# Moving the activation transposes of the q/k heads, the mixer output and the second-norm input from TensorE/PSUM to 32x32 block transposes on VectorE

A Trainium2 kernel in Tile, reviewed for correctness before it was run.

## The reference

~~~python
import math
import jax
import jax.numpy as jnp
from jax import lax
import numpy as np
D_MODEL = 2048
BATCH = 1
SEQ = 256
DEPTH = 1
A_HEADS = 4
A_QK_DIM = 256
A_V_DIM = 512
A_CONV = 4
CHUNK = 128
B_HEADS = 8
B_HEAD_DIM = 128
Q_BLOCK = 128
D_FF = 5632
FFN_CONV = 3
EPS = 1e-6
A_QK = A_HEADS * A_QK_DIM
A_V = A_HEADS * A_V_DIM
B_QK = B_HEADS * 2 * B_HEAD_DIM
B_V = B_HEADS * 2 * B_HEAD_DIM
SPLIT_SIZES = (2 * A_QK, A_V, A_V, 2 * A_HEADS, B_QK, B_QK, B_V, D_MODEL, D_MODEL)
P_IN = sum(SPLIT_SIZES)
kernel_name = 'hybrid_mlstm_diffattn_convffn'
def rmsnorm(x, g):
    xf = x.astype(jnp.float32)
    y = xf * lax.rsqrt(jnp.mean(xf * xf, axis=-1, keepdims=True) + EPS)
    return (y * g.astype(jnp.float32)).astype(x.dtype)
def causal_dwconv(x, w, b):
    k_w = w.shape[0]
    s = x.shape[1]
    xp = jnp.pad(x, ((0, 0), (k_w - 1, 0), (0, 0)))
    y = b + xp[:, 0:s, :] * w[0]
    for j in range(1, k_w):
        y = y + xp[:, j:j + s, :] * w[j]
    return y
def alibi_slopes(n):
    return jnp.asarray(2.0 ** (-8.0 * np.arange(1, n + 1) / n), dtype=jnp.float32)
def mlstm_chunkwise(q, k, v, i_pre, f_pre):
    bsz, nh, s, dk = q.shape
    dv = v.shape[-1]
    nc = s // CHUNK
    def to_chunks(a):
        a = a.reshape((bsz, nh, nc, CHUNK) + a.shape[3:])
        return jnp.moveaxis(a, 2, 0)
    logf = jax.nn.log_sigmoid(f_pre)
    logi = i_pre
    tril = jnp.tril(jnp.ones((CHUNK, CHUNK), dtype=bool))
    def step(carry, inp):
        c_st, n_st, m_st = carry
        qc, kc, vc, li, lf = inp
        b = jnp.cumsum(lf, axis=-1)
        dmat = jnp.where(tril, b[..., :, None] - b[..., None, :] + li[..., None, :], -jnp.inf)
        inter = b + m_st[..., None]
        m_t = jnp.maximum(jnp.max(dmat, axis=-1), inter)
        w_in = jnp.exp(dmat - m_t[..., None])
        g_inter = jnp.exp(inter - m_t)
        p = jnp.einsum('bhtd,bhsd->bhts', qc, kc) * w_in
        num = jnp.einsum('bhts,bhsv->bhtv', p, vc) + g_inter[..., None] * jnp.einsum('bhtd,bhdv->bhtv', qc, c_st)
        den = jnp.sum(p, axis=-1) + g_inter * jnp.einsum('bhtd,bhd->bht', qc, n_st)
        h = num / jnp.maximum(jnp.abs(den), jnp.exp(-m_t))[..., None]
        b_last = b[..., -1]
        ws = b_last[..., None] - b + li
        m_new = jnp.maximum(b_last + m_st, jnp.max(ws, axis=-1))
        decay = jnp.exp(b_last + m_st - m_new)
        ws = jnp.exp(ws - m_new[..., None])
        c_new = decay[..., None, None] * c_st + jnp.einsum('bhs,bhsd,bhsv->bhdv', ws, kc, vc)
        n_new = decay[..., None] * n_st + jnp.einsum('bhs,bhsd->bhd', ws, kc)
        return (c_new, n_new, m_new), h
    init = (jnp.zeros((bsz, nh, dk, dv), jnp.float32),
            jnp.zeros((bsz, nh, dk), jnp.float32),
            jnp.zeros((bsz, nh), jnp.float32))
    _, h = lax.scan(step, init, (to_chunks(q), to_chunks(k), to_chunks(v), to_chunks(logi), to_chunks(logf)))
    h = jnp.moveaxis(h, 0, 2)
    return h.reshape(bsz, nh, s, dv)
def diff_attention(q, k, v, lam, lam_init, subln_g):
    bsz, nh, s = q.shape[:3]
    nb = s // Q_BLOCK
    slopes = alibi_slopes(nh)[:, None, None, None]
    pos = jnp.arange(s)
    scale = B_HEAD_DIM ** -0.5
    qb = jnp.moveaxis(q.reshape(bsz, nh, nb, Q_BLOCK, 2, B_HEAD_DIM), 2, 0)
    def block(args):
        qblk, i = args
        t = i * Q_BLOCK + jnp.arange(Q_BLOCK)
        dist = t[:, None] - pos[None, :]
        logits = jnp.einsum('bhqcd,bhkcd->bhcqk', qblk, k) * scale - slopes * dist.astype(jnp.float32)
        logits = jnp.where(dist >= 0, logits, -jnp.inf)
        p = jax.nn.softmax(logits, axis=-1)
        a = p[:, :, 0] - lam * p[:, :, 1]
        return jnp.einsum('bhqk,bhkv->bhqv', a, v)
    o = lax.map(block, (qb, jnp.arange(nb)))
    o = rmsnorm(o, subln_g) * (1.0 - lam_init)
    o = jnp.transpose(o, (1, 0, 3, 2, 4))
    return o.reshape(bsz, s, nh * 2 * B_HEAD_DIM)
def setup_inputs(seed: int = 0) -> dict:
    key = jax.random.key(seed)
    ks = jax.random.split(key, 20)
    f32 = jnp.float32
    nrm = lambda kk, shape: jax.random.normal(kk, shape, dtype=f32)
    x = nrm(ks[0], (BATCH, SEQ, D_MODEL))
    norm1_g = 1.0 + 0.02 * nrm(ks[1], (DEPTH, D_MODEL))
    w_in = nrm(ks[2], (DEPTH, D_MODEL, P_IN)) * D_MODEL ** -0.5
    i_bias = 0.1 * nrm(ks[3], (DEPTH, A_HEADS))
    f_bias = jnp.linspace(3.0, 6.0, A_HEADS, dtype=f32)[None, :] + 0.1 * nrm(ks[4], (DEPTH, A_HEADS))
    if_bias = jnp.concatenate([i_bias, f_bias], axis=-1)
    qk_conv_w = nrm(ks[5], (DEPTH, A_CONV, 2 * A_QK)) * A_CONV ** -0.5
    qk_conv_b = 0.02 * nrm(ks[6], (DEPTH, 2 * A_QK))
    mlstm_norm_g = 1.0 + 0.02 * nrm(ks[7], (DEPTH, A_V))
    q_norm_g = 1.0 + 0.02 * nrm(ks[8], (DEPTH, B_HEAD_DIM))
    k_norm_g = 1.0 + 0.02 * nrm(ks[9], (DEPTH, B_HEAD_DIM))
    diff_lambda = 0.1 * nrm(ks[10], (DEPTH, 4, B_HEAD_DIM))
    subln_g = 1.0 + 0.02 * nrm(ks[11], (DEPTH, 2 * B_HEAD_DIM))
    w_out = nrm(ks[12], (DEPTH, D_MODEL, D_MODEL)) * D_MODEL ** -0.5
    norm2_g = 1.0 + 0.02 * nrm(ks[13], (DEPTH, D_MODEL))
    w_up = nrm(ks[14], (DEPTH, D_MODEL, 2 * D_FF)) * D_MODEL ** -0.5
    ffn_conv_w = nrm(ks[15], (DEPTH, FFN_CONV, 2 * D_FF)) * FFN_CONV ** -0.5
    ffn_conv_b = 0.02 * nrm(ks[16], (DEPTH, 2 * D_FF))
    w_down = nrm(ks[17], (DEPTH, D_FF, D_MODEL)) * D_FF ** -0.5
    return {'x': x, 'norm1_g': norm1_g, 'w_in': w_in, 'if_bias': if_bias,
            'qk_conv_w': qk_conv_w, 'qk_conv_b': qk_conv_b, 'mlstm_norm_g': mlstm_norm_g,
            'q_norm_g': q_norm_g, 'k_norm_g': k_norm_g, 'diff_lambda': diff_lambda,
            'subln_g': subln_g, 'w_out': w_out, 'norm2_g': norm2_g, 'w_up': w_up,
            'ffn_conv_w': ffn_conv_w, 'ffn_conv_b': ffn_conv_b, 'w_down': w_down}
def reference(x, norm1_g, w_in, if_bias, qk_conv_w, qk_conv_b, mlstm_norm_g, q_norm_g, k_norm_g,
              diff_lambda, subln_g, w_out, norm2_g, w_up, ffn_conv_w, ffn_conv_b, w_down):
    f32 = jnp.float32
    bsz, s, _ = x.shape
    split_idx = np.cumsum(SPLIT_SIZES)[:-1].tolist()
    for l in range(DEPTH):
        h = rmsnorm(x, norm1_g[l])
        proj = h @ w_in[l]
        a_qk, a_v, a_o, a_if, b_q, b_k, b_v, g_a, g_b = jnp.split(proj, split_idx, axis=-1)
        qk = jax.nn.silu(causal_dwconv(a_qk, qk_conv_w[l], qk_conv_b[l]))
        a_q, a_k = jnp.split(qk, 2, axis=-1)
        q_m = a_q.reshape(bsz, s, A_HEADS, A_QK_DIM).transpose(0, 2, 1, 3).astype(f32) * (A_QK_DIM ** -0.5)
        k_m = a_k.reshape(bsz, s, A_HEADS, A_QK_DIM).transpose(0, 2, 1, 3).astype(f32)
        v_m = a_v.reshape(bsz, s, A_HEADS, A_V_DIM).transpose(0, 2, 1, 3).astype(f32)
        gates = (a_if + if_bias[l]).astype(f32).reshape(bsz, s, 2, A_HEADS)
        i_pre = gates[:, :, 0].transpose(0, 2, 1)
        f_pre = gates[:, :, 1].transpose(0, 2, 1)
        h_m = mlstm_chunkwise(q_m, k_m, v_m, i_pre, f_pre)
        h_m = rmsnorm(h_m, mlstm_norm_g[l].reshape(A_HEADS, 1, A_V_DIM))
        h_m = h_m.transpose(0, 2, 1, 3).reshape(bsz, s, A_V)
        y_a = jax.nn.sigmoid(a_o) * h_m.astype(x.dtype)
        q_d = rmsnorm(b_q.reshape(bsz, s, B_HEADS, 2, B_HEAD_DIM).astype(f32), q_norm_g[l]).transpose(0, 2, 1, 3, 4)
        k_d = rmsnorm(b_k.reshape(bsz, s, B_HEADS, 2, B_HEAD_DIM).astype(f32), k_norm_g[l]).transpose(0, 2, 1, 3, 4)
        v_d = b_v.reshape(bsz, s, B_HEADS, 2 * B_HEAD_DIM).transpose(0, 2, 1, 3).astype(f32)
        lam_init = 0.8 - 0.6 * math.exp(-0.3 * l)
        lp = diff_lambda[l].astype(f32)
        lam = jnp.exp(jnp.sum(lp[0] * lp[1])) - jnp.exp(jnp.sum(lp[2] * lp[3])) + lam_init
        y_b = diff_attention(q_d, k_d, v_d, lam, lam_init, subln_g[l]).astype(x.dtype)
        y = jax.nn.sigmoid(g_a) * y_a + jax.nn.sigmoid(g_b) * y_b
        x = x + y @ w_out[l]
        h = rmsnorm(x, norm2_g[l])
        u = causal_dwconv(h @ w_up[l], ffn_conv_w[l], ffn_conv_b[l])
        u_g, u_v = jnp.split(u, 2, axis=-1)
        x = x + (jax.nn.silu(u_g) * u_v) @ w_down[l]
    return x
_drawn_inputs = setup_inputs
def setup_inputs(seed=0):
    import zlib
    import numpy as np
    out = dict(_drawn_inputs(seed))
    spreads = {}
    factors = {'norm1_g': 2.955,
     'qk_conv_b': 51.916,
     'mlstm_norm_g': 83.138,
     'q_norm_g': 5.984,
     'k_norm_g': 5.604,
     'subln_g': 63.884,
     'norm2_g': 12.2,
     'ffn_conv_b': 12.498}
    for name, (base, spread) in spreads.items():
        noise = np.random.default_rng([zlib.crc32(name.encode()), seed]).standard_normal(out[name].shape)
        drawn = base * np.exp(spread * noise) if base else spread * noise
        out[name] = jnp.asarray(drawn.astype(out[name].dtype))
    for name, factor in factors.items():
        out[name] = (out[name] * factor).astype(out[name].dtype)
    return out
~~~

## The kernel before

This version passed the check below.

~~~python
import math
from contextlib import ExitStack
import numpy as np
import concourse.bass as bass
import concourse.tile as tile
from concourse import mybir
from concourse._compat import with_exitstack
from concourse.masks import make_identity
F32 = mybir.dt.float32
F32R = mybir.dt.float32r
AF = mybir.ActivationFunctionType
ALU = mybir.AluOpType
AX = mybir.AxisListType
P = 128
S = 256
DM = 2048
KT = DM // P
DFF = 5632
NFT = DFF // P
EPS = 1e-6
AH, AQK, AV = 4, 256, 512
BH, BD = 8, 128
O_AV = 2 * AH * AQK
O_AO = O_AV + AH * AV
O_IF = O_AO + AH * AV
O_BQ = O_IF + 2 * AH
O_BK = O_BQ + BH * 2 * BD
O_BV = O_BK + BH * 2 * BD
O_GA = O_BV + BH * 2 * BD
O_GB = O_GA + DM
LAM_INIT = 0.8 - 0.6 * math.exp(0.0)
BIG = 1e30
AHEAD = 100
class Slots:
    def __init__(self):
        self.now = 0
        self.todo = {}
    def after(self, n, fn):
        self.todo.setdefault(self.now + n, []).append(fn)
    def tick(self):
        self.now += 1
        for fn in self.todo.pop(self.now, []):
            fn()
    def flush(self):
        while self.todo:
            self.tick()
@with_exitstack
def block_kernel(ctx: ExitStack, tc, x, xT, w_in, ifb, qkw, mg, qg, kg, dl, sg, w_out,
                 g1, g2, w_up, fw, w_down, out):
    nc = tc.nc
    ctx.enter_context(tc.manual_schedule(engines={mybir.EngineType.PE}))
    const = ctx.enter_context(tc.tile_pool(name="const", bufs=1))
    wp = ctx.enter_context(tc.tile_pool(name="wp", bufs=1))
    xp = ctx.enter_context(tc.tile_pool(name="xp", bufs=1))
    psum = ctx.enter_context(tc.tile_pool(name="psum", bufs=4, space=bass.MemoryType.PSUM))
    slots = Slots()
    def acc():
        return psum.tile([P, 512], F32, tag="acc", name="acc")
    def side():
        return psum.tile([P, 512], F32, tag="side", name="side")
    def load_chunk(dmas, ahead=AHEAD):
        with tc.high_priority(offset=ahead):
            raw = wp.tile([P, 2048], F32, tag="raw", name="raw", bufs=3)
            for view, src in dmas(raw):
                nc.sync.dma_start(view, src)
            parts = []
            for i in range(2):
                hi = wp.tile([P, 1024], F32R, tag="whi", name="whi", bufs=4)
                lo = wp.tile([P, 1024], F32R, tag="wlo", name="wlo", bufs=4)
                r = raw[:, i * 1024:(i + 1) * 1024]
                nc.scalar.copy(hi, r)
                nc.vector.tensor_tensor(lo, r, hi.bitcast(F32), ALU.subtract)
                parts += [(hi[:, n * 512:(n + 1) * 512], lo[:, n * 512:(n + 1) * 512]) for n in range(2)]
        return parts
    def col_chunk(w, c, col, ahead=AHEAD):
        def dmas(raw):
            yield (raw.rearrange("p (k n) -> p k n", n=512),
                   w[c * 512:(c + 1) * 512, col:col + 512].rearrange("(k p) n -> p k n", p=P))
        return load_chunk(dmas, ahead)
    def t_block(w, col, ah, al):
        ps = [acc(), acc()]
        for c in range(4):
            parts = col_chunk(w, c, col)
            for i in range(2):
                for k in (2 * i, 2 * i + 1):
                    whi, wlo = parts[k]
                    first, last = c == 0 and k == 0, c == 3 and k == 3
                    for t in range(2):
                        tok = slice(t * P, (t + 1) * P)
                        nc.tensor.matmul(ps[t], ah[c][:, k, tok], whi, start=first, stop=False)
                        nc.tensor.matmul(ps[t], ah[c][:, k, tok], wlo, start=False, stop=False)
                        nc.tensor.matmul(ps[t], al[c][:, k, tok], whi, start=False, stop=last)
                slots.tick()
        return ps
    def f_group(load, ah, al, ps=None, chunks=range(4)):
        ps = ps or [acc(), acc()]
        for c in chunks:
            parts = load(c)
            for i in range(2):
                for k in (2 * i, 2 * i + 1):
                    first, last = c == 0 and k == 0, c == 3 and k == 3
                    for f in range(4):
                        o = ps[f // 2][:, (f % 2) * S:(f % 2 + 1) * S]
                        whi, wlo = (t[:, f * P:(f + 1) * P] for t in parts[k])
                        st = first and f % 2 == 0
                        kw = dict(skip_group_check=True)
                        nc.tensor.matmul(o, whi, ah[c][:, k, :], start=st, stop=False, **kw)
                        nc.tensor.matmul(o, whi, al[c][:, k, :], start=False, stop=False, **kw)
                        nc.tensor.matmul(o, wlo, ah[c][:, k, :], start=False, stop=last, **kw)
                slots.tick()
        return ps
    def xtiles(c):
        both = xp.tile([P, 4, 2, S], F32R, tag=f"x{c}", name=f"x{c}")
        return both[:, :, 0], both[:, :, 1], both
    def split_scaled(hi, lo, src, scale):
        nc.scalar.activation(hi, src, AF.Copy, scale=scale)
        nc.vector.scalar_tensor_tensor(lo, src, scale, hi.bitcast(F32), ALU.mult, ALU.subtract)
    warm = const.tile([P, 1], F32, name="warm")
    nc.vector.memset(warm, 0.0)
    nc.scalar.copy(warm, warm)
    g1c = const.tile([P, KT], F32, name="g1c")
    nc.scalar.dma_start(g1c, g1)
    hh, hl = [], []
    p0 = ExitStack()
    start = p0.enter_context(tc.tile_pool(name="start", bufs=1))
    def first_load(c):
        hi, lo, _ = xtiles(c)
        hh.append(hi)
        hl.append(lo)
        def scaled(k, src):
            split_scaled(hi[:, k], lo[:, k], src, g1c[:, 4 * c + k:4 * c + k + 1])
        if c > 1:
            raw = start.tile([P, 4, S], F32, name=f"xr{c}")
            nc.sync.dma_start(raw, xT[c * 512:(c + 1) * 512].rearrange("(k p) n -> p k n", p=P))
            for k in range(4):
                scaled(k, raw[:, k])
            return col_chunk(w_in, c, 0, 0)
        parts = []
        for k in range(4):
            row = slice((4 * c + k) * P, (4 * c + k + 1) * P)
            wr = start.tile([P, 512], F32, name=f"wr{c}{k}")
            nc.sync.dma_start(wr, w_in[row, :512])
            xr = start.tile([P, S], F32, name=f"xr{c}{k}")
            nc.sync.dma_start(xr, xT[row])
            whi = start.tile([P, 512], F32R, name=f"wh{c}{k}")
            wlo = start.tile([P, 512], F32R, name=f"wl{c}{k}")
            nc.scalar.copy(whi, wr)
            scaled(k, xr)
            nc.vector.tensor_tensor(wlo, wr, whi.bitcast(F32), ALU.subtract)
            parts.append((whi, wlo))
        return parts
    ps0 = f_group(first_load, hh, hl)
    ident = const.tile([P, P], F32, name="ident")
    make_identity(nc, ident)
    ones = const.tile([P, P], F32, name="ones")
    nc.vector.memset(ones, 1.0)
    mhalf = const.tile([P, 16], F32, name="mhalf")
    nc.vector.memset(mhalf, -0.5)
    def load_const(name, shape, src):
        t = const.tile(shape, F32, name=name)
        nc.sync.dma_start(t, src)
        return t
    qkwc = load_const("qkwc", [P, KT, 5], qkw)
    fwc = load_const("fwc", [P, 2 * NFT, 4], fw)
    g2c = load_const("g2c", [P, KT], g2)
    qgc = load_const("qgc", [P, 1], qg)
    kgc = load_const("kgc", [P, 1], kg)
    ib = load_const("ib", [AH, 2], ifb)
    sgb = load_const("sgb", [P, 2 * BD], sg.partition_broadcast(P))
    nc.vector.tensor_scalar_mul(sgb, sgb, 1.0 - LAM_INIT)
    def rstd(out_, ss, n, count):
        nc.vector.tensor_scalar(out_, ss, 1.0 / count, EPS, ALU.mult, ALU.add)
        nc.gpsimd.tensor_tensor(out_, out_, mhalf[:, :n], ALU.pow)
    def row_norm(ssq, name):
        rs = const.tile([P, 2], F32, name=name)
        nc.vector.tensor_reduce(rs, ssq, AX.X, ALU.add)
        rstd(rs, rs, 2, DM)
        rsb = const.tile([P, S], F32, name="rsb")
        def spread():
            ps = side()
            for t in range(2):
                diag = const.tile([P, P], F32, name=f"diag{t}")
                nc.vector.tensor_scalar_mul(diag, ident, rs[:, t:t + 1])
                nc.tensor.matmul(ps[:, t * P:(t + 1) * P], ones, diag, start=True, stop=True)
            nc.vector.tensor_copy(rsb, ps[:, :S])
        return rs, rsb, spread
    sel = start.tile([AH, AH, P], F32, name="sel")
    nc.gpsimd.memset(sel, 0.0)
    nc.gpsimd.affine_select(sel, sel, pattern=[[-1, AH], [0, P]], compare_op=ALU.not_equal,
                            fill=1.0, base=0, channel_multiplier=1)
    cmask = start.tile([P, P], F32, name="cmask")
    nc.gpsimd.memset(cmask, 0.0)
    nc.gpsimd.affine_select(cmask, cmask, pattern=[[1, P]], compare_op=ALU.is_ge,
                            fill=BIG, base=0, channel_multiplier=-1)
    selr = const.tile([AH, AH, P], F32R, name="selr")
    nc.scalar.copy(selr, sel)
    cmr = const.tile([P, 2, P], F32R, name="cmr")
    nc.scalar.copy(cmr, cmask.unsqueeze(1).broadcast_to([P, 2, P]))
    identr = const.tile([P, P], F32R, name="identr")
    nc.scalar.copy(identr, ident)
    ifr = const.tile([P, KT, 36], F32, name="ifr")
    nc.gpsimd.memset(ifr, 0.0)
    for n in range(2):
        nc.sync.dma_start(ifr[:, :, 32 * n:32 * n + AH],
                          w_in[:, O_IF + n * AH:O_IF + (n + 1) * AH].rearrange("(k p) n -> p k n", p=P))
    xs = start.tile([P, 2, DM], F32, name="xs")
    ssx = const.tile([P, 2, 4], F32, name="ssx")
    ps2 = None
    for t in range(2):
        ps2 = f_group(lambda c: col_chunk(w_in, c, 2 * 512), hh, hl, ps2, [t])
        nc.sync.dma_start(xs[:, t], x[t * P:(t + 1) * P])
        for n in range(4):
            junk = start.tile([P, 512], F32, tag="junk", name="junk", bufs=2)
            nc.scalar.activation(junk, xs[:, t, n * 512:(n + 1) * 512], AF.Square,
                                 accum_out=ssx[:, t, n:n + 1])
    rs1, rsb1, spread1 = row_norm(ssx, "rs1")
    dlb = start.tile([P, 4, BD], F32, name="dlb")
    nc.sync.dma_start(dlb, dl.partition_broadcast(P))
    dpr = start.tile([P, 2, BD], F32, name="dpr")
    nc.vector.tensor_tensor(dpr[:, 0], dlb[:, 0], dlb[:, 1], ALU.mult)
    nc.vector.tensor_tensor(dpr[:, 1], dlb[:, 2], dlb[:, 3], ALU.mult)
    lsum = const.tile([P, 2], F32, name="lsum")
    nc.vector.tensor_reduce(lsum, dpr, AX.X, ALU.add)
    nc.scalar.activation(lsum, lsum, AF.Exp)
    nlam = const.tile([P, 1], F32, name="nlam")
    nc.vector.tensor_tensor(nlam, lsum[:, 1:2], lsum[:, 0:1], ALU.subtract)
    nc.vector.tensor_scalar_add(nlam, nlam, -LAM_INIT)
    p0.close()
    p1, p3 = ExitStack(), ExitStack()
    py = p3.enter_context(tc.tile_pool(name="py", bufs=1, side="right"))
    pa = p1.enter_context(tc.tile_pool(name="pa", bufs=1))
    dist = const.tile([P, S], F32, name="dist")
    nc.gpsimd.iota(dist, pattern=[[1, S]], base=-P, channel_multiplier=-1,
                   allow_small_or_imprecise_dtypes=True)
    nc.gpsimd.affine_select(dist, dist, pattern=[[-1, S]], compare_op=ALU.is_ge,
                            fill=-BIG, base=P, channel_multiplier=1)
    tus = [const.tile([P, 2, 3 + S], F32, name=f"tu{i}") for i in range(3)]
    for t in tus:
        nc.gpsimd.memset(t[:, :, 0:3], 0.0)
    n_tu = [0]
    def next_tu():
        n_tu[0] += 1
        return tus[n_tu[0] % 3]
    def conv(pool, src, rsb, w, ft, taps):
        tu = next_tu()
        nc.vector.tensor_tensor(tu[:, :, 3:], src, rsb.unsqueeze(1).broadcast_to([P, 2, S]), ALU.mult)
        cv = pool.tile([P, 2, S], F32, tag="cv", name="cv", bufs=4)
        for f in range(2):
            wf = w[:, ft[f]]
            nc.scalar.activation(cv[:, f], tu[:, f, 3:], AF.Identity,
                                 scale=wf[:, taps - 1:taps], bias=wf[:, taps:taps + 1])
            for d in range(1, taps):
                j = taps - 1 - d
                nc.vector.scalar_tensor_tensor(cv[:, f], tu[:, f, 3 - d:3 - d + S], wf[:, j:j + 1],
                                               cv[:, f], ALU.mult, ALU.add)
        return cv
    qk = {}
    def heads(g, ps):
        for b in range(2):
            ft = [4 * g + 2 * b, 4 * g + 2 * b + 1]
            cv = conv(pa, ps[b].rearrange("p (f s) -> p f s", f=2), rsb1, qkwc, ft, 4)
            o = pa.tile([P, 2, S], F32, tag=f"qk{g // 2}{b}", name="qk", bufs=1)
            nc.scalar.activation(o, cv, AF.Silu)
            qk[2 * g + b] = o
    def qk_group(g):
        heads(g, f_group(lambda c: col_chunk(w_in, c, g * 512), hh, hl))
    gate = {}
    def gates():
        ws = []
        for n, tag in enumerate(("qT", "kT")):
            w = pa.tile([P, KT // 2, 100], F32R, tag=tag, name="ifw")
            r = ifr[:, n * KT // 2:(n + 1) * KT // 2]
            nc.scalar.copy(w[:, :, :36], r)
            nc.vector.tensor_tensor(w[:, :, 64:], r, w[:, :, :36].bitcast(F32), ALU.subtract)
            nc.scalar.copy(w[:, :, 36:64], r[:, :, 4:32])
            ws.append(w)
        def rows():
            ps = side()
            for k in range(KT):
                a, b = hh[k // 4][:, k % 4], hl[k // 4][:, k % 4]
                w = ws[k // 8][:, k % 8]
                nc.tensor.matmul(ps[:100, :S], w, a, start=k == 0, stop=k == KT - 1, skip_group_check=True)
                nc.tensor.matmul(ps[:36, :S], w[:, :36], b, start=False, stop=k == KT - 1, skip_group_check=True)
            rows4 = pa.tile([AH, 4, S], F32, tag="qn", name="rows4")
            li, f, e, lf = (rows4[:, n] for n in range(4))
            for n, r in enumerate((li, f)):
                nc.scalar.copy(r, ps[64 + 32 * n:64 + 32 * n + AH, :S])
                nc.vector.tensor_tensor(r, ps[32 * n:32 * n + AH, :S], r, ALU.add)
                nc.vector.tensor_tensor(r, r, rsb1[:AH], ALU.mult)
                nc.vector.tensor_scalar_add(r, r, ib[:, n:n + 1])
            nc.scalar.activation(e, f, AF.Abs)
            nc.scalar.activation(e, e, AF.Exp, scale=-1.0)
            nc.scalar.activation(e, e, AF.Ln, bias=1.0)
            nc.vector.scalar_tensor_tensor(lf, f, 0.0, e, ALU.min, ALU.subtract)
            rows3 = pa.tile([AH, 2 * S + S + P], F32, tag="yb", name="rows3")
            b, nm, a = rows3[:, :S], rows3[:, S:2 * S], rows3[:, 2 * S:]
            mx = pa.tile([AH, S + P], F32, tag="gb", name="mx", bufs=1)
            for c in range(2):
                cs = slice(c * P, (c + 1) * P)
                nc.vector.tensor_tensor_scan(b[:, cs], ones[:AH, :], lf[:, cs], 0.0, ALU.mult, ALU.add)
            nc.vector.tensor_tensor(a[:, :S], li, b, ALU.subtract)
            nc.vector.tensor_scalar_add(a[:, S:], a[:, :P], b[:, P - 1:P])
            nc.vector.tensor_tensor_scan(mx[:, :P], a[:, :P], a[:, :P], 0.0, ALU.max, ALU.max)
            m1 = pa.tile([AH, 1], F32, name="m1")
            nc.vector.tensor_tensor(m1, b[:, P - 1:P], mx[:, P - 1:P], ALU.add)
            nc.vector.tensor_tensor_scan(mx[:, P:S], a[:, P:S], a[:, P:S], m1, ALU.max, ALU.max)
            nc.vector.scalar_tensor_tensor(nm, b, -1.0, mx[:, :S], ALU.mult, ALU.subtract)
            nc.vector.tensor_scalar_min(nm, nm, 88.0)
            nc.vector.tensor_copy(mx[:, S:], mx[:, P:S])
            mh = pa.tile([AH, S + P], F32R, name="mh")
            nc.scalar.copy(mh, mx)
            ml = pa.tile([AH, S + P], F32R, name="ml")
            nc.vector.tensor_tensor(ml, mx, mh.bitcast(F32), ALU.subtract)
            gate["mx"] = mh, ml
            def cols():
                pc = side()
                for n, src in enumerate((a[:, :P], a[:, P:S], a[:, S:], nm[:, :P], nm[:, P:])):
                    nc.tensor.transpose(pc[:, n * AH:(n + 1) * AH], src, ident[:AH, :AH])
                ac = pa.tile([P, 3, AH], F32, name="ac")
                em = pa.tile([P, 2, AH], F32, name="em")
                nc.vector.tensor_copy(ac, pc[:, :3 * AH].rearrange("p (n h) -> p n h", h=AH))
                nc.scalar.activation(em, pc[:, 3 * AH:5 * AH].rearrange("p (n h) -> p n h", h=AH), AF.Exp)
                gate["ac"], gate["em"] = ac, em
            slots.after(8, cols)
        slots.after(4, rows)
    def mlstm(j, v, hm):
        gb = pa.tile([P, AV], F32, tag="gb", name="gb", bufs=1)
        nc.gpsimd.dma_start(gb, mg[:, j * AV:(j + 1) * AV].partition_broadcast(P))
        q, k = qk[j], qk[AH + j]
        pm, pq = side(), side()
        kw = dict(skip_group_check=True)
        for n, mx in enumerate(gate["mx"]):
            nc.tensor.matmul(pm[:, :3 * P], selr[:, j], mx, start=n == 0, stop=False, **kw)
        nc.tensor.matmul(pm[:, :S], identr, cmr.rearrange("p n s -> p (n s)"), start=False, stop=True, **kw)
        first = pq.rearrange("p (n s) -> p n s", s=S)[:, :, :P]
        for d in range(2):
            nc.tensor.matmul(first, k[:, d, :P], q[:, d], start=d == 0, stop=False, **kw)
            nc.tensor.matmul(pq[:, P:S], k[:, d, P:], q[:, d, P:], start=False, stop=d == 1, **kw)
        w = pa.tile([P, 3 * P], F32, tag="wt", name="wt", bufs=1)
        ac = gate["ac"]
        for n in range(3):
            nc.scalar.activation(w[:, n * P:(n + 1) * P], pm[:, n * P:(n + 1) * P], AF.Exp,
                                 scale=-1.0, bias=ac[:, n, j:j + 1])
        pt = pa.tile([P, 3 * P], F32, tag="ptm", name="ptm", bufs=1)
        nc.vector.scalar_tensor_tensor(pt, pq[:, :3 * P], AQK ** -0.5, w, ALU.mult, ALU.mult)
        pth = pa.tile([P, 3 * P], F32R, tag="wt", name="pth", bufs=1)
        nc.scalar.copy(pth, pt)
        ptl = pa.tile([P, 3 * P], F32R, tag="sq", name="ptl", bufs=1)
        nc.vector.tensor_tensor(ptl, pt, pth.bitcast(F32), ALU.subtract)
        vh, vl = v
        def values(t):
            def go():
                pv, pd = side(), side()
                blocks = [(0, 0)] if t == 0 else [(2, 0), (1, 1)]
                for n, (blk, c) in enumerate(blocks):
                    hi, lo = (a[:, blk * P:(blk + 1) * P] for a in (pth, ptl))
                    f, l = n == 0, n == len(blocks) - 1
                    nc.tensor.matmul(pd[:, 0:1], pt[:, blk * P:(blk + 1) * P], ones[:, 0:1], start=f, stop=l)
                    nc.tensor.matmul(pv, hi, vh[:, c], start=f, stop=False)
                    nc.tensor.matmul(pv, hi, vl[:, c], start=False, stop=False)
                    nc.tensor.matmul(pv, lo, vh[:, c], start=False, stop=l)
                r = pa.tile([P, 4], F32, tag="mr", name="mr", bufs=2)
                nc.scalar.activation(r[:, 0:1], pd[:, 0:1], AF.Abs)
                nc.vector.tensor_tensor(r[:, 0:1], r[:, 0:1], gate["em"][:, t, j:j + 1], ALU.max)
                nc.vector.reciprocal(r[:, 1:2], r[:, 0:1])
                sq = py.tile([P, 512], F32, tag="yh3", name="sq", bufs=1)
                nc.scalar.activation(sq, pv, AF.Square, scale=r[:, 1:2], accum_out=r[:, 2:3])
                rstd(r[:, 3:4], r[:, 2:3], 1, AV)
                nc.vector.tensor_tensor(r[:, 3:4], r[:, 3:4], r[:, 1:2], ALU.mult)
                nc.vector.scalar_tensor_tensor(hm[:, t], pv, r[:, 3:4], gb, ALU.mult, ALU.mult)
            return go
        slots.after(2, values(0))
        slots.after(3, values(1))
    def qk_norm(ps, gain, dst, wait):
        st = pa.tile([P, 2, 4], F32, tag="st", name="st", bufs=2)
        for t in range(2):
            sq = pa.tile([P, 512], F32, tag="sq", name="sq", bufs=1)
            nc.scalar.activation(sq, ps[t], AF.Square, scale=rs1[:, t:t + 1])
            nc.vector.tensor_reduce(st[:, t], sq.rearrange("p (g d) -> p g d", d=BD), AX.X, ALU.add)
        rstd(st.rearrange("p t g -> p (t g)"), st.rearrange("p t g -> p (t g)"), 8, BD)
        qn = pa.tile([P, 2, 4, BD], F32, tag="qn", name="qn", bufs=1)
        for t in range(2):
            nc.vector.tensor_scalar_mul(st[:, t], st[:, t], rs1[:, t:t + 1])
            nc.vector.tensor_tensor(qn[:, t], ps[t].rearrange("p (g d) -> p g d", d=BD),
                                    st[:, t].unsqueeze(2).broadcast_to([P, 4, BD]), ALU.mult)
        def turn():
            for t in range(2):
                pt = side()
                for g in range(4):
                    nc.tensor.transpose(pt[:, g * P:(g + 1) * P], qn[:, t, g], ident)
                nc.scalar.activation(dst[:, :, t * P:(t + 1) * P],
                                     pt.rearrange("p (g s) -> p g s", s=P), AF.Copy, scale=gain[:, 0:1])
        slots.after(wait, turn)
    scale = BD ** -0.5
    def attention(h, hl_, t, qT, kT, v, yb):
        ns = (t + 1) * P
        slope = 2.0 ** (-8.0 * (h + 1) / BH)
        def logits():
            ps = side()
            sv = ps[:, :2 * ns].rearrange("p (c s) -> p c s", c=2)
            for c in range(2):
                g = 2 * hl_ + c
                nc.tensor.matmul(sv[:, c], qT[:, g, t * P:(t + 1) * P], kT[:, g, :ns], start=True, stop=True)
            lg = pa.tile([P, 2, ns], F32, tag="L", name="lg", bufs=1)
            nc.vector.scalar_tensor_tensor(lg, dist[:, S - ns:].unsqueeze(1).broadcast_to([P, 2, ns]),
                                           slope / scale, sv, ALU.mult, ALU.add)
            m = pa.tile([P, 6], F32, tag="am", name="am", bufs=3)
            nc.vector.tensor_reduce(m[:, 0:2], lg, AX.X, ALU.max)
            nc.vector.tensor_scalar_mul(m[:, 0:2], m[:, 0:2], -scale)
            pw = pa.tile([P, 2, ns], F32, tag="pw", name="pw", bufs=2)
            for c in range(2):
                nc.scalar.activation(pw[:, c], lg[:, c], AF.Exp, scale=scale, bias=m[:, c:c + 1],
                                     accum_out=m[:, 2 + c:3 + c])
            nc.vector.reciprocal(m[:, 4:6], m[:, 2:4])
            nc.vector.tensor_scalar_mul(m[:, 5:6], m[:, 5:6], nlam[:, 0:1])
            nc.vector.tensor_scalar_mul(pw[:, 0], pw[:, 0], m[:, 4:5])
            nc.vector.scalar_tensor_tensor(pw[:, 0], pw[:, 1], m[:, 5:6], pw[:, 0], ALU.mult, ALU.add)
            def turn():
                pt = side()
                for n in range(t + 1):
                    nc.tensor.transpose(pt[:, n * P:(n + 1) * P], pw[:, 0, n * P:(n + 1) * P], ident)
                at = [pa.tile([P, ns], F32R, tag=tag, name=tag, bufs=2) for tag in ("ath", "atl")]
                nc.scalar.copy(at[0], pt[:, :ns])
                nc.vector.tensor_tensor(at[1], pt[:, :ns], at[0].bitcast(F32), ALU.subtract)
                def values():
                    po = side()
                    for n in range(t + 1):
                        ah, al = (a[:, n * P:(n + 1) * P] for a in at)
                        vh, vl = (a[:, n, hl_ * 2 * BD:(hl_ + 1) * 2 * BD] for a in v)
                        nc.tensor.matmul(po[:, :2 * BD], ah, vh, start=n == 0, stop=False)
                        nc.tensor.matmul(po[:, :2 * BD], ah, vl, start=False, stop=False)
                        nc.tensor.matmul(po[:, :2 * BD], al, vh, start=False, stop=n == t)
                    r = pa.tile([P, 2], F32, tag="ar", name="ar", bufs=2)
                    sq = pa.tile([P, 512], F32, tag="sq", name="sq", bufs=1)
                    nc.scalar.activation(sq[:, :2 * BD], po[:, :2 * BD], AF.Square, accum_out=r[:, 0:1])
                    rstd(r[:, 1:2], r[:, 0:1], 1, 2 * BD)
                    nc.vector.scalar_tensor_tensor(yb[:, t, hl_ * 2 * BD:(hl_ + 1) * 2 * BD], po[:, :2 * BD],
                                                   r[:, 1:2], sgb, ALU.mult, ALU.mult)
                slots.after(2, values)
            slots.after(4, turn)
        return logits
    yh, yl = [], []
    def mixer(j):
        ps = t_block(w_in, O_AV + j * 512, hh, hl)
        v = (pa.tile([P, 2, 512], F32R, tag="v", name="vh"),
             pa.tile([P, 2, 512], F32R, tag="qn", name="vl"))
        for t in range(2):
            split_scaled(v[0][:, t], v[1][:, t], ps[t], rs1[:, t:t + 1])
        hm = pa.tile([P, 2, 512], F32, tag="hm", name="hm")
        slots.after(2, lambda: mlstm(j, v, hm))
        qT = pa.tile([P, 4, S], F32, tag="qT", name="qT")
        kT = pa.tile([P, 4, S], F32, tag="kT", name="kT")
        qk_norm(t_block(w_in, O_BQ + j * 512, hh, hl), qgc, qT, 4)
        qk_norm(t_block(w_in, O_BK + j * 512, hh, hl), kgc, kT, 4)
        ps = t_block(w_in, O_BV + j * 512, hh, hl)
        bv = (pa.tile([P, 2, 512], F32R, tag="bv", name="bvh"),
              py.tile([P, 2, 512], F32R, tag="yl3", name="bvl"))
        for t in range(2):
            split_scaled(bv[0][:, t], bv[1][:, t], ps[t], rs1[:, t:t + 1])
        yb = pa.tile([P, 2, 512], F32, tag="yb", name="yb")
        for n, (hl_, t) in enumerate([(0, 0), (0, 1), (1, 0), (1, 1)]):
            slots.after(1 + 3 * n, attention(2 * j + hl_, hl_, t, qT, kT, bv, yb))
        def gated(col, dst):
            ps = t_block(w_in, col + j * 512, hh, hl)
            for t in range(2):
                sgm = pa.tile([P, 512], F32, tag="sgm", name="sgm", bufs=2)
                nc.scalar.activation(sgm, ps[t], AF.Sigmoid, scale=rs1[:, t:t + 1])
                nc.vector.tensor_tensor(dst[:, t], dst[:, t], sgm, ALU.mult)
        gated(O_AO, hm)
        gated(O_GA, hm)
        gated(O_GB, yb)
        for t in range(2):
            nc.vector.tensor_tensor(hm[:, t], hm[:, t], yb[:, t], ALU.add)
        hi = py.tile([P, 4, S], F32R, name=f"yh{j}")
        lo = py.tile([P, 4, S], F32R, name=f"yl{j}")
        yh.append(hi)
        yl.append(lo)
        def turn():
            for n in range(2):
                pt = side()
                for m in range(2):
                    for t in range(2):
                        nc.tensor.transpose(pt[:, m * S + t * P:m * S + (t + 1) * P],
                                            hm[:, t, (2 * n + m) * P:(2 * n + m + 1) * P], ident)
                o = slice(2 * n, 2 * n + 2)
                pv = pt.rearrange("p (m s) -> p m s", s=S)
                nc.scalar.copy(hi[:, o], pv)
                nc.vector.tensor_tensor(lo[:, o], pv, hi[:, o].bitcast(F32), ALU.subtract)
        slots.after(4, turn)
    gates()
    slots.after(2, lambda: (spread1(), heads(0, ps0)))
    heads(2, f_group(lambda c: col_chunk(w_in, c, 2 * 512), hh, hl, ps2, [2, 3]))
    mixer(0)
    mixer(1)
    qk_group(1)
    qk_group(3)
    mixer(2)
    mixer(3)
    p2 = ExitStack()
    ss2 = const.tile([P, 2, 4], F32, name="ss2")
    z = []
    for n in range(4):
        ps = t_block(w_out, n * 512, yh, yl)
        if n == 0:
            p1.close()
            pb = p2.enter_context(tc.tile_pool(name="pb", bufs=1, reuse_waits="tile"))
            x2 = pb.tile([P, 2, DM], F32, name="x2")
            nc.scalar.dma_start(x2, x.rearrange("(t p) d -> p t d", p=P))
        cs = slice(n * 512, (n + 1) * 512)
        for t in range(2):
            nc.vector.tensor_tensor(x2[:, t, cs], ps[t], x2[:, t, cs], ALU.add)
            sq = pb.tile([P, 512], F32, tag="sq2", name="sq2", bufs=1)
            nc.scalar.activation(sq, x2[:, t, cs], AF.Square, accum_out=ss2[:, t, n:n + 1])
        hi, lo, both = xtiles(n)
        z.append(both)
        def turn(n=n, hi=hi, lo=lo):
            for b in range(2):
                pt = side()
                for m in range(2):
                    k = 4 * n + 2 * b + m
                    for t in range(2):
                        nc.tensor.transpose(pt[:, m * S + t * P:m * S + (t + 1) * P],
                                            x2[:, t, k * P:(k + 1) * P], ident)
                for m in range(2):
                    k = 4 * n + 2 * b + m
                    split_scaled(hi[:, 2 * b + m], lo[:, 2 * b + m], pt[:, m * S:(m + 1) * S],
                                 g2c[:, k:k + 1])
        slots.after(3, turn)
    p3.close()
    rs2, rsb2, spread2 = row_norm(ss2, "rs2")
    slots.after(7, spread2)
    def wide_group(w, col, bank):
        ps = [bank() for _ in range(4)]
        for c in range(4):
            parts = col_chunk(w, c, col)
            for i in range(2):
                for k in (2 * i, 2 * i + 1):
                    first, last = c == 0 and k == 0, c == 3 and k == 3
                    for f in range(4):
                        whi, wlo = (t[:, f * P:(f + 1) * P] for t in parts[k])
                        nc.tensor.matmul(ps[f], whi, z[c][:, k].rearrange("p t s -> p (t s)"),
                                         start=first, stop=last, skip_group_check=True)
                        nc.tensor.matmul(ps[f][:, :S], wlo, z[c][:, k, 0],
                                         start=False, stop=last, skip_group_check=True)
                slots.tick()
        return ps
    def ffn_conv(ps, ft):
        res = []
        for b in range(2):
            u = pc.tile([P, 2, S], F32, tag="u", name="u", bufs=3)
            for f in range(2):
                p = ps[2 * b + f]
                nc.scalar.copy(u[:, f], p[:, S:])
                nc.vector.tensor_tensor(u[:, f], p[:, :S], u[:, f], ALU.add)
            res.append(conv(pc, u, rsb2, fwc, [ft + 2 * b, ft + 2 * b + 1], 3))
        return res
    act = []
    for g in range(NFT // 4):
        ps = wide_group(w_up, g * 512, acc)
        if g == 0:
            pc = p2.enter_context(tc.tile_pool(name="pc", bufs=1))
        gs = ffn_conv(ps, 4 * g)
        for t in gs:
            nc.scalar.activation(t, t, AF.Silu)
        for t, v in zip(gs, ffn_conv(wide_group(w_up, DFF + g * 512, side), NFT + 4 * g)):
            a = pc.tile([P, 2, S], F32, name=f"act{len(act)}")
            nc.vector.tensor_tensor(a, t, v, ALU.mult)
            act.append(a)
    slots.flush()
    ps = [[acc() if n < 2 else side() for t in range(2)] for n in range(4)]
    for ks in [(0, 1)] + [(k,) for k in range(2, NFT - 2)] + [(NFT - 2, NFT - 1)]:
        parts = {}
        for k in ks:
            if k % 2 == 0:
                ah = pc.tile([P, 2, S], F32R, tag="ah", name="ah", bufs=2)
                al = pc.tile([P, 2, S], F32R, tag="al", name="al", bufs=2)
                nc.scalar.copy(ah, act[k // 2])
                nc.vector.tensor_tensor(al, act[k // 2], ah.bitcast(F32), ALU.subtract)
            parts[k] = ah, al, load_chunk(lambda raw: [(raw, w_down[k * P:(k + 1) * P, :])])
        for n in range(4):
            cs = slice(n * 512, (n + 1) * 512)
            for t in range(2):
                tok = slice(t * P, (t + 1) * P)
                for k in ks:
                    h_, l_ = (a[:, k % 2, tok] for a in parts[k][:2])
                    whi, wlo = parts[k][2][n]
                    nc.tensor.matmul(ps[n][t], h_, whi, start=k == 0, stop=False)
                    nc.tensor.matmul(ps[n][t], h_, wlo, start=False, stop=False)
                    nc.tensor.matmul(ps[n][t], l_, whi, start=False, stop=k == NFT - 1)
                if ks[-1] == NFT - 1:
                    nc.vector.tensor_tensor(x2[:, t, cs], ps[n][t], x2[:, t, cs], ALU.add)
                    nc.sync.dma_start(out[tok, cs], x2[:, t, cs])
    p2.close()
def kernel(x, norm1_g, w_in, if_bias, qk_conv_w, qk_conv_b, mlstm_norm_g, q_norm_g, k_norm_g,
           diff_lambda, subln_g, w_out, norm2_g, w_up, ffn_conv_w, ffn_conv_b, w_down):
    import concourse.bacc as bacc
    from concourse.bass_utils import run_bass_kernel_spmd
    def cols(a):
        a = np.asarray(a)
        a = a.reshape(a.shape[:-1] + (-1, P))
        return np.moveaxis(np.moveaxis(a, -1, 0), -1, 1)
    x0 = np.asarray(x)[0]
    arrays = {
        "x": x0,
        "xT": x0.T,
        "w_in": np.asarray(w_in)[0],
        "ifb": np.asarray(if_bias)[0].reshape(2, AH).T,
        "qkw": cols(np.concatenate([qk_conv_w[0], qk_conv_b], axis=0)),
        "mg": mlstm_norm_g,
        "qg": np.asarray(q_norm_g).T,
        "kg": np.asarray(k_norm_g).T,
        "dl": diff_lambda[0],
        "sg": subln_g,
        "w_out": np.asarray(w_out)[0],
        "g1": cols(norm1_g[0]),
        "g2": cols(norm2_g[0]),
        "w_up": np.asarray(w_up)[0],
        "fw": cols(np.concatenate([ffn_conv_w[0], ffn_conv_b], axis=0)),
        "w_down": np.asarray(w_down)[0],
    }
    arrays = {n: np.ascontiguousarray(a) for n, a in arrays.items()}
    nc = bacc.Bacc("TRN2", target_bir_lowering=False, num_devices=1)
    args = [nc.dram_tensor(n, a.shape, mybir.dt.from_np(a.dtype), kind="ExternalInput").ap()
            for n, a in arrays.items()]
    out = nc.dram_tensor("out", (S, DM), F32, kind="ExternalOutput").ap()
    with tile.TileContext(nc) as tc:
        block_kernel(tc, *args, out)
    r = run_bass_kernel_spmd(nc, [arrays], core_ids=[0])
    return r.results[0]["out"].reshape(1, S, DM)
~~~

## The change

The kernel spends TensorE slots and `side` PSUM banks on plain layout changes. This version adds `block_turn`, which builds a full 128x128 turn from sixteen VectorE 32x32 block transposes, each covering both token halves and all four feature blocks. The delayed `turn` closures in `qk_norm`, `mixer` and the `w_out` loop become straight-line SBUF-to-SBUF code. Gains, hi/lo splits and scales are then applied from SBUF staging tiles.

~~~diff
--- before.py
+++ after.py
@@ -322,8 +322,14 @@
                 nc.scalar.activation(em, pc[:, 3 * AH:5 * AH].rearrange("p (n h) -> p n h", h=AH), AF.Exp)
                 gate["ac"], gate["em"] = ac, em
             slots.after(8, cols)
         slots.after(4, rows)
+    def block_turn(dst, src):
+        v = dst.rearrange("p m (t s) -> p t m s", t=2)
+        for a in range(4):
+            for b in range(4):
+                nc.vector.transpose(v[32 * b:32 * b + 32, :, :, 32 * a:32 * a + 32],
+                                    src[32 * a:32 * a + 32, :, :, 32 * b:32 * b + 32])
     def mlstm(j, v, hm):
         gb = pa.tile([P, AV], F32, tag="gb", name="gb", bufs=1)
         nc.gpsimd.dma_start(gb, mg[:, j * AV:(j + 1) * AV].partition_broadcast(P))
         q, k = qk[j], qk[AH + j]
@@ -370,9 +376,9 @@
                 nc.vector.scalar_tensor_tensor(hm[:, t], pv, r[:, 3:4], gb, ALU.mult, ALU.mult)
             return go
         slots.after(2, values(0))
         slots.after(3, values(1))
-    def qk_norm(ps, gain, dst, wait):
+    def qk_norm(ps, gain, dst):
         st = pa.tile([P, 2, 4], F32, tag="st", name="st", bufs=2)
         for t in range(2):
             sq = pa.tile([P, 512], F32, tag="sq", name="sq", bufs=1)
             nc.scalar.activation(sq, ps[t], AF.Square, scale=rs1[:, t:t + 1])
@@ -382,16 +388,10 @@
         for t in range(2):
             nc.vector.tensor_scalar_mul(st[:, t], st[:, t], rs1[:, t:t + 1])
             nc.vector.tensor_tensor(qn[:, t], ps[t].rearrange("p (g d) -> p g d", d=BD),
                                     st[:, t].unsqueeze(2).broadcast_to([P, 4, BD]), ALU.mult)
-        def turn():
-            for t in range(2):
-                pt = side()
-                for g in range(4):
-                    nc.tensor.transpose(pt[:, g * P:(g + 1) * P], qn[:, t, g], ident)
-                nc.scalar.activation(dst[:, :, t * P:(t + 1) * P],
-                                     pt.rearrange("p (g s) -> p g s", s=P), AF.Copy, scale=gain[:, 0:1])
-        slots.after(wait, turn)
+        block_turn(dst, qn)
+        nc.scalar.activation(dst, dst, AF.Copy, scale=gain[:, 0:1])
     scale = BD ** -0.5
     def attention(h, hl_, t, qT, kT, v, yb):
         ns = (t + 1) * P
         slope = 2.0 ** (-8.0 * (h + 1) / BH)
@@ -449,10 +449,10 @@
         hm = pa.tile([P, 2, 512], F32, tag="hm", name="hm")
         slots.after(2, lambda: mlstm(j, v, hm))
         qT = pa.tile([P, 4, S], F32, tag="qT", name="qT")
         kT = pa.tile([P, 4, S], F32, tag="kT", name="kT")
-        qk_norm(t_block(w_in, O_BQ + j * 512, hh, hl), qgc, qT, 4)
-        qk_norm(t_block(w_in, O_BK + j * 512, hh, hl), kgc, kT, 4)
+        qk_norm(t_block(w_in, O_BQ + j * 512, hh, hl), qgc, qT)
+        qk_norm(t_block(w_in, O_BK + j * 512, hh, hl), kgc, kT)
         ps = t_block(w_in, O_BV + j * 512, hh, hl)
         bv = (pa.tile([P, 2, 512], F32R, tag="bv", name="bvh"),
               py.tile([P, 2, 512], F32R, tag="yl3", name="bvl"))
         for t in range(2):
@@ -474,20 +474,12 @@
         hi = py.tile([P, 4, S], F32R, name=f"yh{j}")
         lo = py.tile([P, 4, S], F32R, name=f"yl{j}")
         yh.append(hi)
         yl.append(lo)
-        def turn():
-            for n in range(2):
-                pt = side()
-                for m in range(2):
-                    for t in range(2):
-                        nc.tensor.transpose(pt[:, m * S + t * P:m * S + (t + 1) * P],
-                                            hm[:, t, (2 * n + m) * P:(2 * n + m + 1) * P], ident)
-                o = slice(2 * n, 2 * n + 2)
-                pv = pt.rearrange("p (m s) -> p m s", s=S)
-                nc.scalar.copy(hi[:, o], pv)
-                nc.vector.tensor_tensor(lo[:, o], pv, hi[:, o].bitcast(F32), ALU.subtract)
-        slots.after(4, turn)
+        yt = pa.tile([P, 4, S], F32, tag="yt", name="yt")
+        block_turn(yt, hm.rearrange("p t (m f) -> p t m f", f=P))
+        nc.scalar.copy(hi, yt)
+        nc.vector.tensor_tensor(lo, yt, hi.bitcast(F32), ALU.subtract)
     gates()
     slots.after(2, lambda: (spread1(), heads(0, ps0)))
     heads(2, f_group(lambda c: col_chunk(w_in, c, 2 * 512), hh, hl, ps2, [2, 3]))
     mixer(0)
@@ -512,21 +504,12 @@
             sq = pb.tile([P, 512], F32, tag="sq2", name="sq2", bufs=1)
             nc.scalar.activation(sq, x2[:, t, cs], AF.Square, accum_out=ss2[:, t, n:n + 1])
         hi, lo, both = xtiles(n)
         z.append(both)
-        def turn(n=n, hi=hi, lo=lo):
-            for b in range(2):
-                pt = side()
-                for m in range(2):
-                    k = 4 * n + 2 * b + m
-                    for t in range(2):
-                        nc.tensor.transpose(pt[:, m * S + t * P:m * S + (t + 1) * P],
-                                            x2[:, t, k * P:(k + 1) * P], ident)
-                for m in range(2):
-                    k = 4 * n + 2 * b + m
-                    split_scaled(hi[:, 2 * b + m], lo[:, 2 * b + m], pt[:, m * S:(m + 1) * S],
-                                 g2c[:, k:k + 1])
-        slots.after(3, turn)
+        zt = pb.tile([P, 4, S], F32, tag="zt", name="zt", bufs=2)
+        block_turn(zt, x2[:, :, cs].rearrange("p t (m f) -> p t m f", f=P))
+        for m in range(4):
+            split_scaled(hi[:, m], lo[:, m], zt[:, m], g2c[:, 4 * n + m:4 * n + m + 1])
     p3.close()
     rs2, rsb2, spread2 = row_norm(ss2, "rs2")
     slots.after(7, spread2)
     def wide_group(w, col, bank):
~~~

## The check

The check is the build for the chip, then a run in the instruction-level simulator with its race detector on. The run must end, and the outputs must be finite and agree with the reference within bounds. The ways it can end:

A. it passes
B. a data race: two accesses to the same memory (SBUF, PSUM or DRAM) that nothing orders, a PSUM bank conflict among them
C. a semaphore race: a wait that different increments can meet, or an increment or clear that is not ordered with a wait and can change what the wait sees
D. deadlock or hang: instructions wait on each other for ever, whether the build finds the cycle, the simulator stops, or the run times out
E. NaN or inf turns up in an output or on the way
F. wrong values: finite, but they differ from the reference by more than the check allows
G. a read of memory that was never written or still holds another tile's data, or an access out of bounds
H. the build refuses the kernel: no space, an operand or instruction that the hardware rules do not allow, or a check of the builder such as low-precision accumulation
I. the chip stops the program with an error

## The review, before the run

**SBUF space (least trusted).** The change adds `yt = pa.tile([P, 4, S], F32, tag="yt", name="yt")`, a new tag of 4·256·4 = 4096 B per partition. It also adds `zt` in `pb`, 2 × 4096 B. No SBUF tile is removed, because the deleted closures staged through PSUM. The bytes below are per partition, with tiles rounded to 32 B.

- `const`: the largest are the three `tu` at 2080 each, `ifr` 2304, `selr` 2048 and `fwc` 1408. `sgb`, `rsb`, `cmr`, `dist` and the `diag` pair are 1024 each. `ident`, `ones` and `identr` are 512 each, `qkwc` is 320, and the rest is small. Sum ≈ 19488.
- `wp`: `raw` 3·8192, `whi` 4·4096, `wlo` 4·4096 = 57344.
- `xp`: 4·8192 = 32768.
- `py`: `yh0..3` and `yl0..3`, 8·4096 = 32768. `sq` and `bvl` already borrow `yh3` and `yl3`.
- `pa` before:
  - `cv` 8192 and four `qk` tags 8192.
  - `qT`, `kT`, `qn`, `yb`, `v`, `hm`, `bv` at 4096 each = 28672.
  - `sgm` 4096, `pw` 4096, `ath`+`atl` 4096.
  - `gb`, `sq`, `L` at 2048 each = 6144.
  - `mh`, `ml`, `wt`, `ptm` at 1536 each = 6144.
  - Small tiles ≈ 416.
  - Sum ≈ 70048.

All five pools are live together in the mixer phase. `p3` and `p1` open side by side, and `p1.close()` comes only after the first `w_out` block. The old total is ≈ 212416 B.

The Trainium skill's page "SBUF — State Buffer" gives 224 KiB active less a 16 KiB descriptor scratch on trn2. That leaves about 208 KiB. The previous version therefore fitted with about 576 B to spare, which explains the heavy tag sharing (`ifw` in `qT`, `vl` in `qn`, `bvl` in `yl3`).

With `yt` the total is ≈ 216512 B, about 3.5 KB over. An error in the small tiles cannot recover that much. `yt` has its own tag, so it shares nobody's slot.

**Other phases fit.**
- Start phase: 109600 + 91648 = 201248.
- `w_out` phase: 109600 + `py` 32768 + `pb` 26624 = 168992.
- FFN phase: 109600 + `pb` 26624 + `pc` 67584 = 203808. So `zt` is affordable.

**Transpose indices.** Source `[32a.., t, m, 32b..]` goes to destination `[32b.., t, m, 32a..]`. Since `v = dst.rearrange("p m (t s) -> p t m s", t=2)`, `dst[f, m, t*128+s] = src[s, t, m, f]`, which is what the old TensorE turns gave. Both sides are `[32, 2, 4, 32]`, so each innermost run of 32 is one block. The remaining doubt is whether the builder takes fp32 with three free dims. A refusal there would also be a build failure.

**Quadrants.** Input and output may start in different quadrants. The instruction has one SBUF input, so the two-input hazard does not apply.

**Uninitialised reads.** Sixteen (a, b) pairs cover all 128 partitions and all 128 columns for every t and m. `qT`, `kT`, `yt` and `zt` are fully written before `nc.scalar.activation(dst, dst, ...)`, the copies and `split_scaled`.

**Ordering and slots.**
- `qT` and `kT` reuse the `ifw` slots. `rows` ran at tick 4, before the first `qk_norm`.
- The second `qn` waits only for the first block turn.
- Attention starts after the BV block, so it finds `qT` and `kT` written.
- The last attention `values` run at tick 16 after BV, and `gated` on `yb` comes after 24 ticks.
- `hm` is complete before its turn.
- `xtiles(n)` is written earlier than before, but only after every read of `hh` and `hl` has been issued.
- Tile adds the semaphores, and no tensor escapes its tracking.

**PSUM.** `side` demand drops and `acc` is unchanged. The four slots of each tag still make eight banks.

**Numerics.** VectorE transposes move fp32 values, and the gain and hi/lo splits are the same arithmetic as before.

The expected first failure is at build time: pool `pa` cannot be placed beside `const`, `wp`, `xp` and `py`.

A 10%, B 1%, C 1%, D 2%, E 1%, F 4%, G 1%, H 79%, I 1%.

Forecast: H.

## The result

The version was refused by the build.

~~~text
ValueError: Not enough space for pool "pa" with 72.40625 kb per partition, max_allocated=0 in MemoryType.SB. There was 68.8125 kb per partition left
  Pool allocated at kernel.py:231
  line 610, in kernel: block_kernel(tc, *args, out)
~~~

## The repair

A later version passed the same check. Against the failing version:

~~~diff
--- before.py
+++ after.py
@@ -475,7 +475,7 @@
         lo = py.tile([P, 4, S], F32R, name=f"yl{j}")
         yh.append(hi)
         yl.append(lo)
-        yt = pa.tile([P, 4, S], F32, tag="yt", name="yt")
+        yt = pa.tile([P, 4, S], F32, tag="kT", name="yt")
         block_turn(yt, hm.rearrange("p t (m f) -> p t m f", f=P))
         nc.scalar.copy(hi, yt)
         nc.vector.tensor_tensor(lo, yt, hi.bitcast(F32), ALU.subtract)
~~~

## Why

The fault is the one new tile in the mixer phase: `yt = pa.tile([P, 4, S], F32, tag="yt", name="yt")`. Its tag is new, so pool `pa` (bufs=1) gains a slot of its own: 4 · 256 · 4 = 4096 B per partition. The PSUM-staged `turn` closure it replaces allocated no SBUF tile, so nothing was given back.

The tool's figures agree with this to the byte:

- Pool `pa` asks for 72.40625 kb = 74144 B.
- Subtracting 4096 B leaves 70048 B, the sum counted for `pa` before the change.
- The space left was 68.8125 kb = 70464 B.
- The old `pa` therefore fitted with 416 B to spare, and the new one is 74144 − 70464 = 3680 B too large.

The refusal comes at placement and names the pool, not the tile. A pool's slots are sized over all its tags. `const`, `wp`, `xp` and `py` are all live when `pa` is opened, and `py` is opened just before it on the other side. `pa` stays open until `p1.close()`, after the first `w_out` block. The build stops before any instruction runs, so no ordering or value question arises in this version.

The repair changes one word: `tag="kT"` in place of `tag="yt"`. The slot of tag `kT` already holds 4096 B for `kT = pa.tile([P, 4, S], F32, tag="kT", name="kT")`; the `ifw` tile that used it earlier needs only 8 · 100 · 4 = 3200 B. `yt` has the same shape as `kT`, so the slot does not grow, and `pa` returns to 70048 B.

This is a cure, because the tile borrowed from is dead by then. `kT` is last read by the `logits` matmuls. The latest of these is scheduled with `1 + 3 * n`, n = 3, so it comes 10 ticks after the `O_BV` block. Three `gated` blocks of 8 ticks each run before `block_turn(yt, ...)`, so every `kT` reader stands earlier in the code. In the other direction, `nc.scalar.copy(hi, yt)` and the subtract into `lo` stand before the next mixer's `block_turn(dst, qn)` writes `kT`. Each slot hand-over therefore waits only on earlier code, and no cycle forms.

`block_turn`, the rewritten `qk_norm`, and `zt` with bufs=2 have nothing to do with the refusal. The repair leaves them untouched, and the later version passed the same check. That also settles, for the build and the simulator, that fp32 block transposes with three free dims are accepted and give values within the check's bounds.

Some points stay open. The message does not list the other pools. Taking 208 KiB = 212992 B as the budget, they would hold 212992 − 70464 = 142528 B, against 142368 B counted by hand. Where the other 160 B go is not shown. The meaning of `max_allocated=0` is not shown either.

## On a chip

No program was produced, so nothing reached a chip, but the limit is not only the checker's. The Trainium skill's page "SBUF — State Buffer" gives 224 KiB active per partition on trn2 and about 208 KiB after the DMA-descriptor scratch. If that is the tool's budget, an excess of 3680 B would still lie within the active memory and would come out of that scratch or another live pool; what harm would follow is not run.

## The review in hindsight

The review was right in the letter and in the cause. The deciding step was to add up every pool live in the mixer phase, with `pa` at 70048 B, and then to note that "`yt` has its own tag, so it shares nobody's slot". The tool's request of 74144 B is exactly that sum plus 4096 B.

Two small figures were off. The review put the old margin at "about 576 B to spare" and the excess at "about 3.5 KB" (3520 B by its sums); the message gives 416 B and 3680 B. The 160 B lie outside `pa`, in the other pools or in the assumed total. Against an excess of several kilobytes this could not change the outcome, but for a tile of some 500 B it would have.

The review kept a second route to a refusal open: whether fp32 transposes with three free dims would be taken. The later pass closes that doubt. The review stopped at the excess and did not look for a dead slot of the right size; `kT` was one, by the tick counts the review had already made for the attention steps and the `gated` blocks.

## What to carry to other kernels

When a layout change moves from PSUM staging to SBUF staging, add the new staging tile to the sum of every pool that is open at the same moment, and set it against the usable size, about 208 KiB per partition on trn2. A new tag costs its own slot, times `bufs`, for the pool's whole life, however briefly the tile is used. Heavy tag sharing in a kernel can be a sign that little is left; look for a tag of at least equal size whose tile has had its last read, and check both hand-overs in code order before borrowing it.
